# A change to a kernel

A Trainium2 kernel in Tile. Each change is traced through the code before it is run; then its result is given, and at the end why.

## The inputs

From the reference program:

~~~python
D_MODEL = 1024
BATCH = 1
SEQ = 2048
DEPTH = 1
MIX_WIDTH = D_MODEL
RWKV_WIDTH = MIX_WIDTH // 2
RWKV_HEAD_DIM = 64
RWKV_HEADS = RWKV_WIDTH // RWKV_HEAD_DIM
RWKV_DECAY_LORA = 64
RWKV_AAA_LORA = 64
RWKV_GATE_LORA = 128
RWKV_GN_EPS = 64e-5
GLA_WIDTH = MIX_WIDTH - RWKV_WIDTH
GLA_HEADS = 4
GLA_DV = GLA_WIDTH // GLA_HEADS
GLA_DK = GLA_DV // 2
GLA_KEY_WIDTH = GLA_HEADS * GLA_DK
GLA_GATE_LORA = 16
GLA_GATE_TEMP = 16.0
GLA_CHUNK = 64
CONV_WIDTH = 3
PLE_DIM = 256
D_FF = -(-8 * D_MODEL // (3 * 256)) * 256
NORM_EPS = 1e-6
RWKV_SPLITS = (RWKV_WIDTH, 2 * RWKV_WIDTH, 3 * RWKV_WIDTH,
               3 * RWKV_WIDTH + 2 * RWKV_DECAY_LORA,
               3 * RWKV_WIDTH + 2 * RWKV_DECAY_LORA + RWKV_AAA_LORA)
RWKV_IN_WIDTH = RWKV_SPLITS[-1] + RWKV_GATE_LORA
GLA_SPLITS = (2 * GLA_KEY_WIDTH + GLA_WIDTH, 2 * GLA_KEY_WIDTH + 2 * GLA_WIDTH)
GLA_IN_WIDTH = GLA_SPLITS[-1] + 2 * GLA_GATE_LORA
IN_WIDTH = RWKV_IN_WIDTH + GLA_IN_WIDTH
~~~

The reference program's inputs, by name, type and shape:

~~~text
x: float32 [1, 2048, 1024]
p: float32 [1, 1, 2048, 256]
norm_mix_pre: float32 [1, 1024]
norm_mix_post: float32 [1, 1024]
norm_ffn_pre: float32 [1, 1024]
norm_ffn_post: float32 [1, 1024]
norm_ple: float32 [1, 1024]
w_in: float32 [1, 1024, 3424]
rwkv_mu: float32 [1, 1856]
rwkv_w0: float32 [1, 2, 512]
rwkv_w_up: float32 [1, 2, 64, 512]
rwkv_a0: float32 [1, 512]
rwkv_a_up: float32 [1, 64, 512]
rwkv_g_up: float32 [1, 128, 512]
rwkv_k_k: float32 [1, 512]
rwkv_k_a: float32 [1, 512]
rwkv_r_k: float32 [1, 8, 64]
rwkv_ln_w: float32 [1, 512]
rwkv_ln_b: float32 [1, 512]
gla_conv: float32 [1, 3, 1, 1024]
gla_a_up: float32 [1, 2, 16, 256]
gla_a_b: float32 [1, 2, 256]
gla_norm: float32 [1, 128]
w_out: float32 [1, 1024, 1024]
ffn_gate: float32 [1, 1024, 2816]
ffn_up: float32 [1, 1024, 2816]
ffn_down: float32 [1, 2816, 1024]
ple_proj: float32 [1, 256, 1024]
ple_gate: float32 [1, 1024, 1024]
ple_gate_b: float32 [1, 1024]
~~~

## The kernel

This version passes the check below. Parts that the changes do not touch are left out, as marked.

~~~python
from contextlib import ExitStack
import concourse.bass as bass
import concourse.tile as tile
from concourse import mybir
from concourse.masks import make_identity
F32 = mybir.dt.float32
F32R = mybir.dt.float32r
U8 = mybir.dt.uint8
BF16 = mybir.dt.bfloat16
AF = mybir.ActivationFunctionType
ALU = mybir.AluOpType
PSUM = bass.MemoryType.PSUM
DRAM = bass.MemoryType.DRAM
T = 2048
D = 1024
KT = 8
NQ = 4
TQ = 512
XW = TQ + 2
NFT = 27
DFF = 2816
NFF = DFF // 128
KAPPA = 0.6065306597126334
EPS = 1e-6
GN_EPS = 64e-5
FT_W, FT_AL, FT_G = 0, 1, 2
def ft_rkv(i, p):
    return 3 + 4 * i + p
FT_Q, FT_K, FT_V, FT_GG = 15, 17, 19, 23
PV_MU = 0
PV_W0 = 15
PV_A0 = 23
PV_KK = 27
PV_KA = 31
PV_RK = 35
PV_LNW = 39
PV_LNB = 43
PV_CONV = 47
PV_AB = 71
PV_GN = 75
NPV = 76
class K:
    pass
def mm3(nc, out, ah, al, bh, bl, start, stop, **kw):
    nc.tensor.matmul(out, ah, bh, start=start, stop=False, **kw)
    nc.tensor.matmul(out, ah, bl, start=False, stop=False, **kw)
    nc.tensor.matmul(out, al, bh, start=False, stop=stop, **kw)
def setup(ctx, tc, k):
    nc = tc.nc
    c = ctx.enter_context(tc.tile_pool(name="const", bufs=1))
    k.const = c
    k.ident = c.tile([128, 128], F32, name="ident")
    make_identity(nc, k.ident)
    k.pv = c.tile([128, NPV], F32, name="pv")
    nc.sync.dma_start(k.pv, k.a["pv"])
    k.dT = c.tile([128, 4, 2, 32], F32, name="dT")
def col(k, i, n=1):
    return k.pv[:, i:i + n]
def phase_a(ctx, tc, k):
    nc = tc.nc
    V, S, G = nc.vector, nc.scalar, nc.gpsimd
    pool = lambda name, bufs=1, **kw: ctx.enter_context(tc.tile_pool(name=name, bufs=bufs, **kw))
# ... lines 63 to 67 left out
    pp = pool("pa", 1)
# ... lines 69 to 72 left out
    mu1 = c.tile([128, 15], F32, name="mu1")
    V.tensor_scalar(mu1, col(k, PV_MU, 15), -1.0, 1.0, op0=ALU.mult, op1=ALU.add)
    muh = c.tile([128, 15], F32, name="muh")
    V.tensor_scalar(muh, col(k, PV_MU, 15), 0.5, None, op0=ALU.mult)
    w0h = c.tile([128, 8], F32, name="w0h")
    V.tensor_scalar(w0h, col(k, PV_W0, 8), 0.5, None, op0=ALU.mult)
    a0h = c.tile([128, 4], F32, name="a0h")
    V.tensor_scalar(a0h, col(k, PV_A0, 4), -0.5, None, op0=ALU.mult)
    kks = c.tile([128, 4], F32, name="kks")
    V.tensor_scalar(kks, col(k, PV_KK, 4), 0.7071067811865476, None, op0=ALU.mult)
    ka1 = c.tile([128, 4], F32, name="ka1")
    V.tensor_scalar(ka1, col(k, PV_KA, 4), -0.5, 1.0, op0=ALU.mult, op1=ALU.add)
    kah = c.tile([128, 4], F32, name="kah")
    V.tensor_scalar(kah, col(k, PV_KA, 4), -0.5, None, op0=ALU.mult)
    bo = c.tile([128, 128], F32, name="bo")
# ... lines 88 to 90 left out
    m64 = [c.tile([128, TQ], BF16, name=f"m64_{d}") for d in range(2)]
# ... lines 92 to 95 left out
    m128 = c.tile([128, TQ], BF16, name="m128")
    V.memset(m128, 1.0)
    v4 = m128.rearrange("p (c t) -> p c t", t=128)
    V.memset(v4[0:64, :, 0:1], 0.0)
    V.memset(v4[64:128, :, 127:128], 0.0)
    sg16 = c.tile([128, 1], F32, name="sg16")
    V.memset(sg16[0:64], 0.0625)
    V.memset(sg16[64:128], -0.0625)
    nmix = c.tile([128, D], F32, name="nmix")
    nc.sync.dma_start(nmix, a["norm_mix_pre"].to_broadcast([128, D]))
    wup = c.tile([128, 512], F32, name="wup")
    nc.sync.dma_start(wup, a["w_up"])
    aup = c.tile([96, 512], F32, name="aup")
    nc.sync.dma_start(aup, a["a_up"])
    gup = c.tile([128, 512], F32, name="gup")
    nc.sync.dma_start(gup, a["g_up"])
    msk = c.tile([128, 8, 128], U8, name="msk")
    mf = pp.tile([128, TQ], F32, tag="u", bufs=2, name="mf")[:, :128]
    mg = pp.tile([128, TQ], F32, tag="u", bufs=2, name="mg")[:, :128]
    LV = [64, 32, 16, 8, 4, 2, 1]
    V.tensor_copy(msk[:, 7, :], k.ident)
    prev = None
    for li, n in enumerate([128] + LV):
        nb = 128 // n
# ... lines 120 to 122 left out
        G.affine_select(v, v, pattern=[[-n, nb], [0, n]], compare_op=ALU.is_ge, fill=0.0, base=0, channel_multiplier=1)
        G.affine_select(v, v, pattern=[[n, nb], [0, n]], compare_op=ALU.is_gt, fill=0.0, base=n, channel_multiplier=-1)
        if li > 0:
            d = pp.tile([128, TQ], F32, tag="s", bufs=2, name="mdiff")[:, :128]
# ... lines 127 to 129 left out
    kz = [c.tile([128, TQ], F32, name=f"kz{li}") for li in range(7)]
    for li in range(7):
        G.memset(kz[li], 0.0)
    SF = c.tile([64, 4, 128], F32, name="SF")
    V.memset(SF, 0.0)
    def weights(ft):
        wr = wp.tile([128, KT, 128], F32, tag="wr", name="wr")
        nc.sync.dma_start(wr, a["w_in"][ft])
        wh = wp.tile([128, KT, 128], F32R, tag="wh", name="wh")
        S.copy(wh, wr)
        wl = wp.tile([128, KT, 128], F32R, tag="wl", name="wl")
        G.tensor_sub(wl, wr, wh.bitcast(F32))
        return wh, wl
    def make_xn(q):
        t0 = q * TQ
        xh = xp.tile([128, KT, XW], F32R, tag="xh", bufs=k.xbufs, name="xh")
        xl = xp.tile([128, KT, XW], F32R, tag="xl", bufs=k.xbufs, name="xl")
        for i in range(5):
            n = 128 if i < 4 else 2
            xt = xp.tile([128, D], F32, tag="xt", bufs=2, name="xt")
# ... lines 150 to 158 left out
            st = xp.tile([128, 2], F32, tag="st", bufs=4, name="st")
            jk = xp.tile([128, D], BF16, tag="jk", bufs=1, name="jk")
# ... lines 161 to 164 left out
            if i < 4:
                for g in range(2):
                    pt = ps2.tile([128, 512], F32, tag="ps2", name="pt")
# ... lines 168 to 173 left out
            else:
                pt = ps2.tile([128, 512], F32, tag="ps2", name="pt")
# ... lines 176 to 182 left out
    NB = [(0, 258), (258, 256)]
    def zmat(ft, x):
        wh, wl = weights(ft)
        xh, xl = x
        z = zp.tile([128, XW], F32, tag="z", name="z")
        for c0, n in NB:
            pz = ps.tile([128, 512], F32, tag="psz", name="pz")
            for j in range(KT):
                mm3(nc, pz[:, :n], wh[:, j], wl[:, j], xh[:, j, c0:c0 + n], xl[:, j, c0:c0 + n], j == 0, j == KT - 1)
            S.copy(z[:, c0:c0 + n], pz[:, :n])
        return z
    def mixed(z, i, out):
        s = pp.tile([128, TQ], F32, tag="s", bufs=2, name="s")
        G.tensor_add(s, z[:, 0:TQ], z[:, 2:TQ + 2])
        V.tensor_scalar(out, z[:, 1:TQ + 1], mu1[:, i:i + 1], None, op0=ALU.mult)
        V.scalar_tensor_tensor(out, s, muh[:, i:i + 1], out, op0=ALU.mult, op1=ALU.add)
        return out
    def tokmajor(f, dst):
        pt = ps2.tile([128, 512], F32, tag="ps2", name="pt")
        for j in range(4):
            nc.tensor.transpose(pt[:, 128 * j:128 * j + 128], f[:, 128 * j:128 * j + 128], k.ident)
        S.copy(dst, pt)
    def lora(q, x):
        tw = lp.tile([128, TQ], F32, tag="tw", name="tw")
        mixed(zmat(FT_W, x), 0, tw)
        S.activation(tw, tw, AF.Tanh)
        al = lp.tile([128, TQ], F32, tag="al", name="al")
        mixed(zmat(FT_AL, x), 1, al)
        sg = lp.tile([128, TQ], F32, tag="sg", name="sg")
        mixed(zmat(FT_G, x), 2, sg)
        S.activation(sg, sg, AF.Tanh, scale=0.5)
        V.tensor_scalar(sg, sg, 0.5, 0.5, op0=ALU.mult, op1=ALU.add)
        return tw, al, sg
    def rwkv_pair(q, p, x, lo):
# ... lines 217 to 219 left out
        t = lambda tag, bufs=1: pp.tile([128, TQ], F32, tag=tag, bufs=bufs, name=tag)
        cs = slice(p * 128, p * 128 + 128)
# ... lines 222 to 224 left out
        pg = ps2.tile([128, 512], F32, tag="ps2", name="pg")
# ... lines 226 to 236 left out
        pa = ps2.tile([128, 512], F32, tag="ps2", name="pa")
        nc.tensor.matmul(pa, aup[0:64, cs], al[0:64], start=True, stop=True)
        ta = t("ta")
        S.activation(ta, pa, AF.Tanh, bias=a0h[:, p:p + 1], scale=-0.5)
        sq = t("sq")
        S.activation(sq, kr, AF.Square, scale=col(k, PV_KK + p))
        pss = ps2.tile([128, 512], F32, tag="ps2", name="pss")
        nc.tensor.matmul(pss, bo, sq, start=True, stop=True)
        V.tensor_scalar(sq, pss, 1e-24, None, op0=ALU.max)
        S.activation(sq, sq, AF.Ln)
        S.activation(sq, sq, AF.Exp, scale=-0.5)
# ... lines 248 to 258 left out
        V.scalar_tensor_tensor(rk[h0], r[h0], rks[h0], P1[h0], op0=ALU.mult, op1=ALU.mult)
        V.scalar_tensor_tensor(rk[h1], r[h1], rks[h1], P0[h1], op0=ALU.mult, op1=ALU.mult)
        pb = ps2.tile([128, 512], F32, tag="ps2", name="pb")
        nc.tensor.matmul(pb, bo, rk, start=True, stop=True)
        bv = t("out", 2)
# ... lines 264 to 266 left out
        for d in range(2):
            pu = ps2.tile([128, 512], F32, tag="ps2", name="pu")
# ... lines 269 to 276 left out
            E = pp.tile([128, 8, 65], F32, tag="E", bufs=2, name="E")
# ... lines 278 to 282 left out
            st = pp.tile([128, 8, 2, 64], F32, tag="st", bufs=3, name="st")
# ... lines 284 to 286 left out
            st = pp.tile([128, 8, 2, 64], F32, tag="st", bufs=3, name="st")
# ... lines 288 to 290 left out
    def conv(z, i, out, eng):
        t = gp.tile([128, TQ], F32, tag="cv", bufs=1, name="cv")
        w = lambda j: col(k, PV_CONV + 8 * j + i)
        S.activation(t, z[:, 1:TQ + 1], AF.Identity, scale=w(1))
        V.scalar_tensor_tensor(t, z[:, 0:TQ], w(0), t, op0=ALU.mult, op1=ALU.add)
        V.scalar_tensor_tensor(t, z[:, 2:TQ + 2], w(2), t, op0=ALU.mult, op1=ALU.add)
        s = gp.tile([128, TQ], F32, tag="cs", bufs=2, name="cs")
        S.activation(s, t, AF.Tanh, scale=0.5)
        V.scalar_tensor_tensor(out, s, 1.0, t, op0=ALU.add, op1=ALU.mult)
    def gla(q, x, al):
        ts_ = slice(q * TQ, q * TQ + TQ)
        t = lambda tag, bufs=1, n=TQ: gp.tile([128, n], F32, tag=tag, bufs=bufs, name=tag)
        for i in range(2):
            ab = gp.tile([128, 2, TQ], F32, tag="ab", name="ab")
            bx = gp.tile([128, 2, TQ], F32, tag="bx", name="bx")
            for hh in range(2):
                h = 2 * i + hh
                pg = ps2.tile([128, 512], F32, tag="ps2", name="pgl")
# ... lines 309 to 341 left out
    def gla_head(q, h, b, q2, k2, vt):
        t = lambda tag, bufs=1: gp.tile([128, TQ], F32, tag=tag, bufs=bufs, name=tag)
        F_, B_ = slice(0, 64), slice(64, 128)
# ... lines 345 to 347 left out
        S.activation(qh, b, AF.Exp, scale=sg16)
# ... lines 349 to 353 left out
        S.activation(kh, kh, AF.Exp, scale=0.0625)
# ... lines 355 to 357 left out
        kt = t("kt", 1)
        tokmajor(kh, kt)
        sc = t("sc", 2)
        for li in (7, 0, 1, 2, 3, 4, 5, 6):
            pl = ps2.tile([128, 512], F32, tag="ps2", name="pl")
# ... lines 363 to 385 left out
            if li == 7:
                V.tensor_tensor(w4(sc), w4(pl), mk7, op=ALU.mult)
            else:
                V.copy_predicated(w4(sc), mk, w4(pl))
        po = ps2.tile([128, 512], F32, tag="ps2", name="po")
        pi = ps2.tile([128, 512], F32, tag="ps2", name="pi")
        for j in range(4):
            js = slice(128 * j, 128 * j + 128)
            nc.tensor.matmul(pi[:, js], kt[:, js], vt[:, js], start=True, stop=True)
        ib = t("ot", 1)
        S.copy(ib[B_], pi[B_])
        nc.sync.dma_start(k.d["ib"][h, :, 4 * q:4 * q + 4], w4(ib)[B_])
        for j in range(4):
            js = slice(128 * j, 128 * j + 128)
            nc.tensor.matmul(po[:, js], sc[:, js], vt[:, js], start=True, stop=False)
            nc.tensor.matmul(po[:, js], qh[F_, js], SF[:, h, :], start=False, stop=True)
            V.scalar_tensor_tensor(SF[:, h, :], SF[:, h, :], k.dec[F_, h, 4 * q + j:4 * q + j + 1], pi[F_, js], op0=ALU.mult, op1=ALU.add)
        ot = t("ot", 1)
        S.activation(ot, po, AF.Copy, scale=1.0 / 64.0)
        nc.sync.dma_start(k.d["o"][q * TQ:q * TQ + TQ, 128 * h:128 * h + 128].rearrange("(j p) f -> p j f", p=128), w4(ot))
    mk7 = k.ident.unsqueeze(1).to_broadcast([128, 4, 128])
    x = make_xn(0)
    for q in range(NQ):
# ... lines 409 to 420 left out
def phase_b(ctx, tc, k):
    nc = tc.nc
    V, S, G = nc.vector, nc.scalar, nc.gpsimd
    pool = lambda name, bufs=1, **kw: ctx.enter_context(tc.tile_pool(name=name, bufs=bufs, **kw))
    c = pool("cb")
    xp = pool("xb", 8)
    ip = pool("ib", 2)
    np_ = pool("nb", 1)
    sp = pool("sb", 2)
    yp = pool("yb", 1)
    ps = pool("psc", 4, space=PSUM)
    psf = pool("psf", 2, space=PSUM)
    mask = []
    for d in range(2):
        m = c.tile([128, 2, 64], F32, name=f"gm{d}")
        V.memset(m, 1.0)
        sgn = 1 if d == 0 else -1
        for hh in range(2):
            for b, op in ((0, ALU.is_gt), (1, ALU.is_ge)):
                v = m[64 * hh:64 * hh + 64, b, :]
                G.affine_select(v, v, pattern=[[sgn, 64]], compare_op=op, fill=0.0, base=0, channel_multiplier=-sgn)
        mask.append(m)
    i64 = c.tile([128, 64], F32, name="i64")
    V.tensor_copy(i64[0:64], k.ident[0:64, 0:64])
    V.tensor_copy(i64[64:128], k.ident[64:128, 64:128])
    NW = 2
    wpi = []
    for i in range(NW):
        w = c.tile([128, 2, 4, 128], F32, name=f"wpi{i}")
        V.memset(w, 0.0)
        V.tensor_copy(w[64:128, 0, :, 64:128], i64[64:128].unsqueeze(1).to_broadcast([64, 4, 64]))
        V.tensor_copy(w[0:64, 1, :, 0:64], i64[0:64].unsqueeze(1).to_broadcast([64, 4, 64]))
        wpi.append(w)
    ubd = [c.tile([128, 32, 128], F32, name=f"ubd{i}") for i in range(1)]
    for u in ubd:
        G.memset(u, 0.0)
    HR = [slice(0, 64), slice(64, 128)]
    adt = []
    for i in range(2):
        ad = c.tile([128, 8, 2, 64], F32, name=f"ad{i}")
        for h in range(2):
            V.tensor_copy(ad[HR[h], :, h, :], i64[HR[h]].unsqueeze(1).to_broadcast([64, 8, 64]))
        adt.append(ad)
    wi = ai = 0
    rows = lambda h, b: slice(64 * h + 32 * b, 64 * h + 32 * b + 32)
    cA, cJ = (2, 3), (0, 5)
    orders = (range(4), range(3, -1, -1))
    def grams(p, d):
        lst = np_.tile([128, 32, 32], F32, tag="lst", name="lst")
        X = {}
        for gi in orders[d]:
            cs = slice(8 * gi, 8 * gi + 8)
            ar = ip.tile([128, 8, 2, 64], F32, tag="ar", name="ar")
            nc.sync.dma_start(ar, k.d["ar"][p, d, :, cs])
            bk = ip.tile([128, 8, 2, 64], F32, tag="bk", name="bk")
            nc.sync.dma_start(bk, k.d["bk"][p, d, :, cs])
            x = xp.tile([128, 8, 6, 64], F32, tag="x", name="x")
            X[gi] = x
            for c4 in range(2):
                sl = slice(4 * c4, 4 * c4 + 4)
                for h in range(2):
                    pg = ps.tile([128, 4, 2, 64], F32, tag="ps", name="pg")
                    for j in range(4):
                        nc.tensor.matmul(pg[:, j], bk[HR[h], 4 * c4 + j], ar[HR[h], 4 * c4 + j], start=True, stop=True)
                    o = x[:, sl, 2:0:-1, :] if h == 0 else x[:, sl, 3:5, :]
                    V.tensor_tensor(o, pg, mask[d].unsqueeze(1).to_broadcast([128, 4, 2, 64]), op=ALU.mult)
                pt = ps.tile([128, 4, 2, 64], F32, tag="ps", name="pt")
                for j in range(4):
                    nc.tensor.transpose(pt[:, j], bk[:, 4 * c4 + j], k.ident)
                for h in range(2):
                    S.copy(x[:, sl, cJ[h], :], pt[:, :, h, :])
            for h in range(2):
                for b in range(2):
                    S.copy(lst[rows(h, b), cs, :], x[rows(h, b), :, cA[h], 32 * b:32 * b + 32])
        return X, lst
    def inverse(p, d, X, lst):
        f, g = (0, 1) if d == 0 else (1, 0)
        L = np_.tile([128, 32, 32], F32, tag="L", name="L")
        V.transpose(L, lst.rearrange("p c t -> p t c"))
        U = np_.tile([128, 32, 32], F32, tag="U", name="U")
        V.tensor_copy(U, L)
        tmp = np_.tile([128, 256], F32, tag="tmp", name="tmp")
        E = k.sube
        for s in range(1, 31):
            n = 31 - s
            tv = tmp[:, :n * s].rearrange("p (t u) -> p t u", u=s)
            if d == 0:
                lc, ur, uo = L[:, s + 1:32, s:s + 1], U[:, s:s + 1, 0:s], U[:, s + 1:32, 0:s]
            else:
                q = 31 - s
                lc, ur, uo = L[:, 0:q, q:q + 1], U[:, q:q + 1, q + 1:32], U[:, 0:q, q + 1:32]
            E.tensor_tensor(tv, lc.to_broadcast([128, n, s]), ur.to_broadcast([128, n, s]), op=ALU.mult)
            E.tensor_tensor(uo, uo, tv, op=ALU.add)
        V.memset(U.rearrange("p t s -> p (t s)")[:, 0:1024:33], 1.0)
        ub = ubd[0]
        for h in range(2):
            for b in range(2):
                r = rows(h, b)
                V.transpose(ub[r, :, 64 * h + 32 * b:64 * h + 32 * b + 32].rearrange("p c t -> p t c"), U[r])
        for h in range(2):
            G.memset(ub[rows(h, g), :, 64 * h + 32 * f:64 * h + 32 * f + 32], 0.0)
        un = np_.tile([128, 32, 32], F32, tag="L", name="un")
        V.transpose(un.rearrange("p c s -> p s c"), U.rearrange("p t s -> p s t"))
        qs = np_.tile([128, 32, 32], F32, tag="qs", name="qs")
        for half in range(2):
            hs = slice(16 * half, 16 * half + 16)
            pq = ps.tile([128, 16, 32], F32, tag="ps", name="pq")
            for cc in range(16):
                ch = 16 * half + cc
                for h in range(2):
                    nc.tensor.matmul(pq[rows(h, g), cc], X[ch // 8][rows(h, f), ch % 8, cA[h], 32 * g:32 * g + 32], un[rows(h, f), ch], start=True, stop=True)
            for h in range(2):
                S.copy(qs[rows(h, g), hs], pq[rows(h, g)])
            pq = ps.tile([128, 16, 32], F32, tag="ps", name="pq")
            for cc in range(16):
                ch = 16 * half + cc
                for h in range(2):
                    gc = slice(64 * h + 32 * g, 64 * h + 32 * g + 32)
                    nc.tensor.matmul(pq[rows(h, f), cc], qs[rows(h, g), ch], ub[rows(h, g), ch, gc], start=True, stop=True)
            for h in range(2):
                gc = slice(64 * h + 32 * g, 64 * h + 32 * g + 32)
                S.copy(ub[rows(h, f), hs, gc], pq[rows(h, f)])
        return ub
    def vgroup(p, cs):
        sv = sp.tile([128, 2, 8, 64], F32, tag="sv", bufs=3, name="sv")
        nc.sync.dma_start(sv[64:128, 0], k.d["v"][2 * p, :, cs])
        nc.sync.dma_start(sv[0:64, 1], k.d["v"][2 * p + 1, :, cs])
        return sv
    def chain(p, d, X, ub, yacc):
        nonlocal wi, ai
        order = list(orders[d])
        gs = lambda gi: slice(8 * gi, 8 * gi + 8)
        SV = {order[0]: vgroup(p, gs(order[0]))}
        first = 0 if d == 0 else 7
        for h in range(2):
            V.memset(SV[order[0]][HR[h], h, first], 0.0)
        for n, gi in enumerate(order):
            cs = gs(gi)
            x = X[gi]
            if n < 3:
                SV[order[n + 1]] = vgroup(p, gs(order[n + 1]))
            for h in range(2):
                nc.sync.dma_start(x[HR[h], :, cA[h], :], k.d["ar"][p, d, HR[h], cs, 0, :])
            ad = adt[ai % 2]
            ai += 1
            for h in range(2):
                nc.sync.dma_start(ad[HR[h], :, 1 - h, :], k.d["ar"][p, d, HR[h], cs, 1, :])
            pf = [psf.tile([128, 8, 64], F32, tag=f"pf{h}", name="pf") for h in range(2)]
            for c4 in (range(2) if d == 0 else range(1, -1, -1)):
                sl = slice(4 * c4, 4 * c4 + 4)
                pt = ps.tile([128, 4, 128], F32, tag="ps", name="pt1")
                for j in range(4):
                    nc.tensor.transpose(pt[:, j], x[:, 4 * c4 + j, 2:4, :], k.ident)
                t1 = sp.tile([128, 4, 128], F32, tag="t1", name="t1")
                S.copy(t1, pt)
                pw = ps.tile([128, 4, 128], F32, tag="ps", name="pw")
                for j in range(4):
                    nc.tensor.matmul(pw[:, j], ub[:, 8 * gi + 4 * c4 + j], t1[:, j], start=True, stop=True)
                w = wpi[wi % NW]
                wi += 1
                for h in range(2):
                    S.copy(w[HR[h], h], pw[HR[h]])
                H = []
                for h in range(2):
                    ph = ps.tile([128, 4, 128], F32, tag="ps", name="ph")
                    for j in range(4):
                        nc.tensor.matmul(ph[:, j], w[:, h, j], x[:, 4 * c4 + j, 4 * h:4 * h + 2, :], start=True, stop=True)
                    Ht = sp.tile([128, 4, 128], F32, tag=f"H{h}", name="Ht")
                    V.tensor_tensor(Ht[HR[h]], ph[HR[h]], ad[HR[h], sl].rearrange("p c b t -> p c (b t)"), op=ALU.add)
                    S.copy(Ht[HR[1 - h]], ph[HR[1 - h]])
                    H.append(Ht)
                for j in (range(4) if d == 0 else range(3, -1, -1)):
                    ch = 8 * gi + 4 * c4 + j
                    nx = ch + 1 if d == 0 else ch - 1
                    for h in range(2):
                        nc.tensor.matmul(pf[h][:, 4 * c4 + j], H[h][:, j], SV[gi][:, h, ch % 8], start=True, stop=True)
                        if 0 <= nx < 32:
                            dc = k.dT[HR[h], p, d, ch:ch + 1]
                            if h == 0:
                                V.tensor_scalar(SV[nx // 8][HR[h], h, nx % 8], pf[h][HR[h], 4 * c4 + j], dc, None, op0=ALU.mult)
                            else:
                                S.activation(SV[nx // 8][HR[h], h, nx % 8], pf[h][HR[h], 4 * c4 + j], AF.Copy, scale=dc)
            for h in range(2):
                r = HR[1 - h]
                if d == 0:
                    S.copy(yacc[r, cs], pf[h][r])
                else:
                    V.tensor_tensor(yacc[r, cs], yacc[r, cs], pf[h][r], op=ALU.add)
    def groupnorm(yacc, pp, slot):
        st = yp.tile([128, 32, 3], F32, tag="gst", bufs=2, name="gst")
        V.tensor_reduce(st[:, :, 0], yacc, axis=mybir.AxisListType.X, op=ALU.add)
        V.tensor_scalar(st[:, :, 0], st[:, :, 0], 1.0 / 64, None, op0=ALU.mult)
        V.tensor_tensor(yacc, yacc, st[:, :, 0:1].to_broadcast([128, 32, 64]), op=ALU.subtract)
        for gi in range(4):
            cs = slice(8 * gi, 8 * gi + 8)
            sq = yp.tile([128, 8, 64], F32, tag="sq", bufs=1, name="sq")
            S.activation(sq, yacc[:, cs], AF.Square)
            V.tensor_reduce(st[:, cs, 1], sq, axis=mybir.AxisListType.X, op=ALU.add)
        V.tensor_scalar(st[:, :, 1], st[:, :, 1], 1.0 / 64, GN_EPS, op0=ALU.mult, op1=ALU.add)
        G.tensor_tensor(st[:, :, 2], st[:, :, 1], k.mhalf.to_broadcast([128, 32]), op=ALU.pow)
        V.tensor_tensor(yacc, yacc, st[:, :, 2:3].to_broadcast([128, 32, 64]), op=ALU.mult)
        nc.sync.dma_start(k.d["yn"][pp, :, :, slot], yacc)
    def finish(pp):
        for gi in range(8):
            yn = yp.tile([128, 4, 2, 64], F32, tag="yn", bufs=2, name="yn")
            nc.sync.dma_start(yn, k.d["yn"][pp, :, 4 * gi:4 * gi + 4])
            pt = ps.tile([128, 4, 2, 64], F32, tag="ps", name="pty")
            for j in range(4):
                nc.tensor.transpose(pt[:, j], yn[:, j], k.ident)
            c0 = 256 * gi
            for h in range(2):
                kt = 2 * pp + h
                bv = ip.tile([128, 256], F32, tag="bvl", bufs=1, name="bvl")
                gg = ip.tile([128, 256], F32, tag="ggl", bufs=1, name="ggl")
                for u in range(2):
                    hd = 4 * pp + 2 * u + h
                    nc.sync.dma_start(bv[HR[u]], k.d["bv"][64 * hd:64 * hd + 64, c0:c0 + 256])
                    nc.sync.dma_start(gg[HR[u]], k.d["g"][64 * hd:64 * hd + 64, c0:c0 + 256])
                v4 = lambda ap: ap.rearrange("p (j t) -> p j t", t=64)
                V.scalar_tensor_tensor(v4(bv), pt[:, :, 1 - h, :], col(k, PV_LNW + kt), v4(bv), op0=ALU.mult, op1=ALU.add)
                V.scalar_tensor_tensor(bv, bv, col(k, PV_LNB + kt), gg, op0=ALU.add, op1=ALU.mult)
                nc.sync.dma_start(k.d["y"][kt, :, c0:c0 + 256], bv)
    units = [(p, d) for p in range(4) for d in range(2)]
    nxt = grams(*units[0])
    for i, (p, d) in enumerate(units):
        X, lst = nxt
        if d == 0:
            yacc = yp.tile([128, 32, 64], F32, tag="yacc", name="yacc")
        ub = inverse(p, d, X, lst)
        if i + 1 < len(units):
            nxt = grams(*units[i + 1])
        chain(p, d, X, ub, yacc)
        if d == 1:
            groupnorm(yacc, p // 2, p % 2)
            if p % 2 == 1:
                finish(p // 2)
def gla_tail(tc, k):
    nc = tc.nc
    V, S, G = nc.vector, nc.scalar, nc.gpsimd
    tp, ps = k.tail_pools
    B_ = slice(64, 128)
    def head(h):
        s = None
        for q in range(NQ - 1, -1, -1):
            qb = tp.tile([128, 512], F32, tag="qk", bufs=2, name="qb")
            nc.sync.dma_start(qb[B_], k.d["qb"][h, :, q * TQ:q * TQ + TQ])
            ib = tp.tile([128, 4, 128], F32, tag="qq", bufs=2, name="ibl")
            nc.sync.dma_start(ib[B_], k.d["ib"][h, :, 4 * q:4 * q + 4])
            o = tp.tile([128, 4, 128], F32, tag="f", bufs=2, name="ol")
            nc.sync.dma_start(o, k.d["o"][q * TQ:q * TQ + TQ, 128 * h:128 * h + 128].rearrange("(j p) f -> p j f", p=128))
            sg = tp.tile([128, 512], F32, tag="cs", bufs=2, name="sgl")
            nc.sync.dma_start(sg, k.d["sg"][128 * h:128 * h + 128, q * TQ:q * TQ + TQ])
            po = ps.tile([128, 4, 128], F32, tag="ps2", name="po")
            for j in range(3, -1, -1):
                if s is None:
                    s = tp.tile([128, 128], F32, tag="vt", bufs=2, name="sbt")
                    V.memset(s[B_], 0.0)
                nc.tensor.matmul(po[:, j], qb[B_, 128 * j:128 * j + 128], s[B_], start=True, stop=True)
                s2 = tp.tile([128, 128], F32, tag="vt", bufs=2, name="sbt")
                V.scalar_tensor_tensor(s2[B_], s[B_], k.dec[B_, h, 4 * q + j:4 * q + j + 1], ib[B_, j], op0=ALU.mult, op1=ALU.add)
                s = s2
            V.scalar_tensor_tensor(o, po, 1.0 / 64, o, op0=ALU.mult, op1=ALU.add)
            sq = tp.tile([128, 4, 128], F32, tag="cv", bufs=1, name="sqt")
            S.activation(sq, o, AF.Square)
            st = tp.tile([128, 8], F32, tag="stt", bufs=2, name="stt")
            V.tensor_reduce(st[:, 0:4], sq, axis=mybir.AxisListType.X, op=ALU.add)
            V.tensor_scalar(st[:, 0:4], st[:, 0:4], 1.0 / 128, EPS, op0=ALU.mult, op1=ALU.add)
            G.tensor_tensor(st[:, 4:8], st[:, 0:4], k.mhalf.to_broadcast([128, 4]), op=ALU.pow)
            V.tensor_tensor(o, o, st[:, 4:8].unsqueeze(2).to_broadcast([128, 4, 128]), op=ALU.mult)
            pt = ps.tile([128, 4, 128], F32, tag="ps2", name="pto")
            for j in range(4):
                nc.tensor.transpose(pt[:, j], o[:, j], k.ident)
            V.scalar_tensor_tensor(sg, pt.rearrange("p j t -> p (j t)"), k.gnh, sg, op0=ALU.mult, op1=ALU.mult)
            nc.sync.dma_start(k.d["y"][4 + h, :, q * TQ:q * TQ + TQ], sg)
    return head
def split(k, nc, pool, src, shape, tag, raw_tag, bufs=None, raw_bufs=None, lo=None):
    raw = pool.tile(shape, F32, tag=raw_tag, bufs=raw_bufs, name="raw")
    nc.sync.dma_start(raw, src)
    hi = pool.tile(shape, F32R, tag=tag + "h", bufs=bufs, name="whi")
    nc.scalar.copy(hi, raw)
    l = pool.tile(shape, F32R, tag=tag + "l", bufs=bufs, name="wlo")
    (lo or nc.gpsimd).tensor_sub(l, raw, hi.bitcast(F32))
    return hi, l
def rms_scale(k, nc, pool, src, n, tag):
    S, V, G = nc.scalar, nc.vector, nc.gpsimd
    st = pool.tile([128, 4], F32, tag=tag, bufs=4, name="rst")
    jk = pool.tile([128, 1024], BF16, tag="jk", bufs=1, name="jk")
    for i, s in enumerate(src):
        S.activation(jk[:, :s.shape[-1]], s, AF.Square, accum_out=st[:, i:i + 1])
    if len(src) == 2:
        V.tensor_add(st[:, 0:1], st[:, 0:1], st[:, 1:2])
    V.tensor_scalar(st[:, 2:3], st[:, 0:1], 1.0 / n, EPS, op0=ALU.mult, op1=ALU.add)
    G.tensor_tensor(st[:, 3:4], st[:, 2:3], k.mhalf, op=ALU.pow)
    return st[:, 3:4]
def transposed_split(k, nc, ps, src, kts, hi, lo, sl):
    for g in range(0, kts, 4):
        n = min(4, kts - g)
        pt = ps.tile([128, 512], F32, tag="ps", name="ptr")
        for j in range(n):
            nc.tensor.transpose(pt[:, 128 * j:128 * j + 128], src[:, 128 * (g + j):128 * (g + j) + 128], k.ident)
        pv = pt[:, :128 * n].rearrange("p (j t) -> p j t", t=128)
        nc.scalar.copy(hi[:, g:g + n, sl], pv)
        nc.vector.tensor_sub(lo[:, g:g + n, sl], pv, hi[:, g:g + n, sl].bitcast(F32))
def hnorm(k, nc, pool, ps, h, nffn, hh, hl, sl):
    r = rms_scale(k, nc, pool, [h], D, "hst")
    hn = pool.tile([128, D], F32, tag="hn", bufs=1, name="hn")
    nc.vector.scalar_tensor_tensor(hn, h, r, nffn, op0=ALU.mult, op1=ALU.mult)
    transposed_split(k, nc, ps, hn, KT, hh, hl, sl)
TB = 1024
def phase_c(ctx, tc, k):
    nc = tc.nc
    V, S, G = nc.vector, nc.scalar, nc.gpsimd
    a = k.a
    big = ctx.enter_context(tc.tile_pool(name="big", bufs=1))
    cp = ctx.enter_context(tc.tile_pool(name="cc", bufs=1))
    bc = lambda pool, n: (lambda t: (nc.sync.dma_start(t, a[n].to_broadcast([128, D])), t)[1])(pool.tile([128, D], F32, name=n))
    nffn = bc(cp, "norm_ffn_pre")
    def big_pair():
        return [big.tile([128, KT, TB], F32R, tag=t, name=t) for t in ("bh", "bl")]
    hT = big_pair()
    ps = ctx.enter_context(tc.tile_pool(name="psC", bufs=8, space=PSUM))
    with ExitStack() as c2:
        w = c2.enter_context(tc.tile_pool(name="wo", bufs=1))
        p = c2.enter_context(tc.tile_pool(name="c1", bufs=2))
        npost = bc(w, "norm_mix_post")
        woh = w.tile([128, KT, D], F32R, name="woh")
        wol = w.tile([128, KT, D], F32R, name="wol")
        for j in range(KT):
            raw = p.tile([128, D], F32, tag="xr", bufs=2, name="wraw")
# ... lines 750 to 752 left out
        for tb in range(T // 256):
            yr = p.tile([128, KT, 256], F32, tag="yr", bufs=1, name="yr")
            nc.sync.dma_start(yr, k.d["y"][:, :, tb * 256:tb * 256 + 256].rearrange("k p t -> p k t"))
            yh = p.tile([128, KT, 256], F32R, tag="yh", name="yh")
            S.copy(yh, yr)
            yl = p.tile([128, KT, 256], F32R, tag="yl", name="yl")
            V.tensor_sub(yl, yr, yh.bitcast(F32))
            for u in range(2):
                t0 = tb * 256 + u * 128
                us = slice(u * 128, u * 128 + 128)
                pyo = [ps.tile([128, 512], F32, tag="ps", name="pyo") for _ in range(2)]
# ... lines 764 to 767 left out
                h = p.tile([128, D], F32, tag="h", name="h")
                x = p.tile([128, D], F32, tag="xr", name="xr")
# ... lines 770 to 778 left out
    with ExitStack() as c2:
        wp = c2.enter_context(tc.tile_pool(name="wf", bufs=3))
        hp = c2.enter_context(tc.tile_pool(name="hf", bufs=4))
        ap = c2.enter_context(tc.tile_pool(name="af", bufs=1))
        p = c2.enter_context(tc.tile_pool(name="c2", bufs=2))
        npost = bc(ap, "norm_ffn_post")
        nt = TB // 128
        acc = ap.tile([128, nt, D], F32, name="acc")
        GF = 2
        for blk in range(T // TB):
            if blk > 0:
                hT = big_pair()
                for i in range(nt):
                    t0 = blk * TB + 128 * i
                    h = p.tile([128, D], F32, tag="h", bufs=1, name="h")
                    nc.sync.dma_start(h, k.d["h"][t0:t0 + 128])
                    hnorm(k, nc, p, ps, h, nffn, hT[0], hT[1], slice(128 * i, 128 * i + 128))
            for fg in range(NFF // GF):
                hid, wd = [], []
                for f in range(GF * fg, GF * fg + GF):
                    gh, gl = split(k, nc, wp, a["ffn_gate"][f], [128, KT, 128], "w", "wr")
                    uh, ul = split(k, nc, wp, a["ffn_up"][f], [128, KT, 128], "w", "wr")
                    hh = hp.tile([128, TB], F32R, tag="hh", name="hh")
                    hl = hp.tile([128, TB], F32R, tag="hl", name="hl")
                    for b in range(TB // 512):
                        bs = slice(512 * b, 512 * b + 512)
                        pg = ps.tile([128, 512], F32, tag="ps", name="pg")
                        for j in range(KT):
                            mm3(nc, pg, gh[:, j], gl[:, j], hT[0][:, j, bs], hT[1][:, j, bs], j == 0, j == KT - 1)
                        pu = ps.tile([128, 512], F32, tag="ps", name="pu")
                        for j in range(KT):
                            mm3(nc, pu, uh[:, j], ul[:, j], hT[0][:, j, bs], hT[1][:, j, bs], j == 0, j == KT - 1)
                        sl = p.tile([128, 512], F32, tag="sl", name="sl")
# ... lines 812 to 817 left out
                for i in range(nt):
                    is_ = slice(128 * i, 128 * i + 128)
                    for c in range(2):
                        cs = slice(512 * c, 512 * c + 512)
                        pd = ps.tile([128, 512], F32, tag="ps", name="pd")
                        for j in range(GF):
                            mm3(nc, pd, hid[j][0][:, is_], hid[j][1][:, is_], wd[j][0][:, cs], wd[j][1][:, cs], j == 0, j == GF - 1)
                        if fg == 0:
                            S.copy(acc[:, i, cs], pd)
                        else:
                            V.tensor_add(acc[:, i, cs], acc[:, i, cs], pd)
            for i in range(nt):
                t0 = blk * TB + 128 * i
                h = p.tile([128, D], F32, tag="h", bufs=1, name="h")
                nc.sync.dma_start(h, k.d["h"][t0:t0 + 128])
                r = rms_scale(k, nc, p, [acc[:, i]], D, "fst")
                o = p.tile([128, D], F32, tag="hn", bufs=1, name="o")
                V.scalar_tensor_tensor(o, acc[:, i], r, npost, op0=ALU.mult, op1=ALU.mult)
                V.tensor_add(o, o, h)
                nc.sync.dma_start(k.d["h2"][t0:t0 + 128], o)
    with ExitStack() as c2:
        w = c2.enter_context(tc.tile_pool(name="wl", bufs=1))
        p = c2.enter_context(tc.tile_pool(name="c3", bufs=2))
# ... lines 841 to 843 left out
        for j in range(KT):
            raw = p.tile([128, D], F32, tag="wraw", bufs=2, name="wraw")
# ... lines 846 to 848 left out
        wph = w.tile([128, 2, D], F32R, name="wph")
        wpl = w.tile([128, 2, D], F32R, name="wpl")
        for j in range(2):
            raw = p.tile([128, D], F32, tag="wraw", bufs=2, name="wraw")
# ... lines 853 to 855 left out
        for i in range(T // 128):
            t0 = 128 * i
            h = p.tile([128, D], F32, tag="h", bufs=3, name="h")
            nc.sync.dma_start(h, k.d["h2"][t0:t0 + 128])
            pe = p.tile([128, 256], F32, tag="pe", name="pe")
            nc.sync.dma_start(pe, a["p"][t0:t0 + 128])
            hh = p.tile([128, KT, 128], F32R, tag="hh", name="hh")
            hl = p.tile([128, KT, 128], F32R, tag="hl", name="hl")
            transposed_split(k, nc, ps, h, KT, hh, hl, slice(0, 128))
            eh = p.tile([128, 2, 128], F32R, tag="eh", name="eh")
            el = p.tile([128, 2, 128], F32R, tag="el", name="el")
            transposed_split(k, nc, ps, pe, 2, eh, el, slice(0, 128))
            ge = p.tile([128, D], F32, tag="ge", name="ge")
            for c in range(2):
                cs = slice(512 * c, 512 * c + 512)
                pg = ps.tile([128, 512], F32, tag="ps", name="pg")
                for j in range(KT):
                    mm3(nc, pg, hh[:, j], hl[:, j], wgh[:, j, cs], wgl[:, j, cs], j == 0, j == KT - 1)
                pe_ = ps.tile([128, 512], F32, tag="ps", name="pe_")
# ... lines 875 to 883 left out
def consts(tc, k):
    nc = tc.nc
    k.mhalf = k.const.tile([128, 1], F32, name="mhalf")
    nc.vector.memset(k.mhalf, -0.5)
    k.one = k.const.tile([128, 1], F32, name="one")
    nc.vector.memset(k.one, 1.0)
    k.gnh = k.const.tile([128, 1], F32, name="gnh")
    nc.vector.tensor_scalar(k.gnh, col(k, PV_GN), 0.5, None, op0=ALU.mult)
    k.dec = k.const.tile([128, 4, 16], F32, name="dec")
DR = {
    "g": (512, T), "bv": (512, T), "sg": (512, T), "v": (8, 64, 32, 64), "ar": (4, 2, 128, 32, 2, 64), "bk": (4, 2, 128, 32, 2, 64),
    "qb": (4, 64, T), "ib": (4, 64, 16, 128), "o": (T, 512), "y": (8, 128, T), "yn": (2, 128, 32, 2, 64), "h": (T, D), "h2": (T, D),
}
def host_layout(I):
    import numpy as np
    f = lambda n: np.asarray(I[n])[0]
    A = {}
    A["x"] = np.ascontiguousarray(f("x"))
    w = f("w_in")
    cols = [w[:, 1536:1664], np.concatenate([w[:, 1664:1728], w[:, 3392:3424], np.zeros((1024, 32), w.dtype)], 1), w[:, 1728:1856]]
    cols += [w[:, 128 * i:128 * i + 128] for i in range(12)]
    cols += [w[:, 1856 + 128 * i:1984 + 128 * i] for i in range(12)]
    A["w_in"] = np.ascontiguousarray(np.stack([c.reshape(8, 128, 128).transpose(1, 0, 2) for c in cols]))
    z32 = np.zeros(64, w.dtype)
    mu = f("rwkv_mu")
    cp = lambda v: list(v.reshape(-1, 128))
    pv = [mu[1536:1664], np.concatenate([mu[1664:1728], z32]), mu[1728:1856]] + cp(mu[:1536])
    pv += cp(f("rwkv_w0")) + cp(f("rwkv_a0")) + cp(f("rwkv_k_k")) + cp(f("rwkv_k_a")) + cp(f("rwkv_r_k"))
    perm = lambda v: [np.concatenate([v.reshape(8, 64)[i], v.reshape(8, 64)[i + 2]]) for i in (0, 1, 4, 5)]
    pv += perm(f("rwkv_ln_w")) + perm(f("rwkv_ln_b"))
    pv += cp(f("gla_conv"))
    ab = f("gla_a_b").reshape(2, 4, 64)
    pv += [ab[:, h].reshape(128) for h in range(4)]
    pv += [f("gla_norm")]
    A["pv"] = np.ascontiguousarray(np.stack(pv, 1))
    A["norm_mix_pre"] = f("norm_mix_pre").reshape(1, 1024)
    A["w_up"] = np.ascontiguousarray(f("rwkv_w_up").reshape(128, 512))
    ga = f("gla_a_up").reshape(2, 16, 4, 64)
    bd = np.zeros((2, 16, 4, 2, 64), w.dtype)
    bd[0, :, :, 0] = ga[0]
    bd[1, :, :, 1] = ga[1]
    A["a_up"] = np.ascontiguousarray(np.concatenate([f("rwkv_a_up"), bd.reshape(32, 512)], 0))
    A["g_up"] = f("rwkv_g_up")
    wo = f("w_out")
    hd = lambda i: wo[64 * i:64 * i + 64]
    A["w_out"] = np.ascontiguousarray(np.stack([np.concatenate([hd(i), hd(i + 2)]) for i in (0, 1, 4, 5)] + [wo[128 * i:128 * i + 128] for i in range(4, 8)]))
    for n in ("ffn_gate", "ffn_up"):
        A[n] = np.ascontiguousarray(f(n).reshape(8, 128, NFF, 128).transpose(2, 1, 0, 3))
    A["ffn_down"] = f("ffn_down").reshape(NFF, 128, D)
    A["ple_gate"] = f("ple_gate").reshape(8, 128, D)
    A["ple_proj"] = f("ple_proj").reshape(2, 128, D)
    A["p"] = np.ascontiguousarray(np.asarray(I["p"])[0, 0])
    for n in ("norm_mix_post", "norm_ffn_pre", "norm_ffn_post", "norm_ple", "ple_gate_b"):
        A[n] = f(n).reshape(1, D)
    return A
def body(tc, k):
    with ExitStack() as ctx:
        setup(ctx, tc, k)
        consts(tc, k)
        dp = ctx.enter_context(tc.tile_pool(name="dram", bufs=1, space=DRAM))
        k.d = {n: dp.tile(list(s), F32, name="d_" + n) for n, s in DR.items()}
        k.what, k.xbufs, k.sube = "rg", 1, tc.nc.gpsimd
        with ExitStack() as c2:
            phase_a(c2, tc, k)
        with ExitStack() as c2:
            phase_b(c2, tc, k)
        with ExitStack() as c2:
            phase_c(c2, tc, k)
def kernel(**inputs):
    import numpy as np
    import concourse.bacc as _bacc
    from concourse.bass_utils import run_bass_kernel_spmd as _run
    A = host_layout(inputs)
    nc = _bacc.Bacc("TRN2", target_bir_lowering=False, num_devices=1)
    k = K()
    k.a = {n: nc.dram_tensor("in_" + n, v.shape, mybir.dt.from_np(v.dtype), kind="ExternalInput").ap() for n, v in A.items()}
    k.out = nc.dram_tensor("out_0", (T, D), F32, kind="ExternalOutput").ap()
    with tile.TileContext(nc) as tc:
        body(tc, k)
    r = _run(nc, [{"in_" + n: v for n, v in A.items()}], core_ids=[0])
    return np.asarray(r.results[0]["out_0"]).reshape(1, T, D)
~~~

## The check

Each version is built for the chip and then run in the instruction-level simulator with its race detector on. The run must end, and the outputs must be finite and agree with the reference within bounds. A version can fail by a data race, a semaphore race, a deadlock, NaN or inf, wrong values, a read of memory that it has not written, or a refusal by the build. The simulator fills memory that was never written with NaN and refuses most reads of bytes that still belong to an earlier tile. Tile gives a tile its slot at its first write; tiles of one tag take their slots in the order in which the code first writes them, while other ready work may be reordered; a deadlock over slots is found when the kernel is built.

## Change 1, to the kernel above

~~~diff
--- before.py
+++ after.py
@@ -457,9 +457,9 @@
     HR = [slice(0, 64), slice(64, 128)]
     adt = []
     for i in range(2):
-        ad = c.tile([128, 8, 2, 64], F32, name=f"ad{i}")
+        ad = c.tile([128, 4, 2, 64], F32, name=f"ad{i}")
         for h in range(2):
-            V.tensor_copy(ad[HR[h], :, h, :], i64[HR[h]].unsqueeze(1).to_broadcast([64, 8, 64]))
+            V.tensor_copy(ad[HR[h], :, h, :], i64[HR[h]].unsqueeze(1).to_broadcast([64, 4, 64]))
         adt.append(ad)
     wi = ai = 0
     rows = lambda h, b: slice(64 * h + 32 * b, 64 * h + 32 * b + 32)
@@ -521,7 +521,7 @@
             G.memset(ub[rows(h, g), :, 64 * h + 32 * f:64 * h + 32 * f + 32], 0.0)
         un = np_.tile([128, 32, 32], F32, tag="L", name="un")
         V.transpose(un.rearrange("p c s -> p s c"), U.rearrange("p t s -> p s t"))
-        qs = np_.tile([128, 32, 32], F32, tag="qs", name="qs")
+        qs = np_.tile([128, 32, 32], F32, tag="lst", name="qs")
         for half in range(2):
             hs = slice(16 * half, 16 * half + 16)
             pq = ps.tile([128, 16, 32], F32, tag="ps", name="pq")
@@ -561,13 +561,12 @@
                 SV[order[n + 1]] = vgroup(p, gs(order[n + 1]))
             for h in range(2):
                 nc.sync.dma_start(x[HR[h], :, cA[h], :], k.d["ar"][p, d, HR[h], cs, 0, :])
-            ad = adt[ai % 2]
-            ai += 1
-            for h in range(2):
-                nc.sync.dma_start(ad[HR[h], :, 1 - h, :], k.d["ar"][p, d, HR[h], cs, 1, :])
             pf = [psf.tile([128, 8, 64], F32, tag=f"pf{h}", name="pf") for h in range(2)]
             for c4 in (range(2) if d == 0 else range(1, -1, -1)):
-                sl = slice(4 * c4, 4 * c4 + 4)
+                ad = adt[ai % 2]
+                ai += 1
+                for h in range(2):
+                    nc.sync.dma_start(ad[HR[h], :, 1 - h, :], k.d["ar"][p, d, HR[h], 8 * gi + 4 * c4:8 * gi + 4 * c4 + 4, 1, :])
                 pt = ps.tile([128, 4, 128], F32, tag="ps", name="pt1")
                 for j in range(4):
                     nc.tensor.transpose(pt[:, j], x[:, 4 * c4 + j, 2:4, :], k.ident)
@@ -586,7 +585,7 @@
                     for j in range(4):
                         nc.tensor.matmul(ph[:, j], w[:, h, j], x[:, 4 * c4 + j, 4 * h:4 * h + 2, :], start=True, stop=True)
                     Ht = sp.tile([128, 4, 128], F32, tag=f"H{h}", name="Ht")
-                    V.tensor_tensor(Ht[HR[h]], ph[HR[h]], ad[HR[h], sl].rearrange("p c b t -> p c (b t)"), op=ALU.add)
+                    V.tensor_tensor(Ht[HR[h]], ph[HR[h]], ad[HR[h]].rearrange("p c b t -> p c (b t)"), op=ALU.add)
                     S.copy(Ht[HR[1 - h]], ph[HR[1 - h]])
                     H.append(Ht)
                 for j in (range(4) if d == 0 else range(3, -1, -1)):
@@ -606,54 +605,64 @@
                     S.copy(yacc[r, cs], pf[h][r])
                 else:
                     V.tensor_tensor(yacc[r, cs], yacc[r, cs], pf[h][r], op=ALU.add)
-    def groupnorm(yacc, pp, slot):
-        st = yp.tile([128, 32, 3], F32, tag="gst", bufs=2, name="gst")
-        V.tensor_reduce(st[:, :, 0], yacc, axis=mybir.AxisListType.X, op=ALU.add)
+            if d == 1:
+                groupnorm(p, gi, yacc)
+    def groupnorm(p, gi, yacc):
+        cs = slice(8 * gi, 8 * gi + 8)
+        y = yacc[:, cs]
+        st = yp.tile([128, 8, 3], F32, tag="gst", bufs=2, name="gst")
+        V.tensor_reduce(st[:, :, 0], y, axis=mybir.AxisListType.X, op=ALU.add)
         V.tensor_scalar(st[:, :, 0], st[:, :, 0], 1.0 / 64, None, op0=ALU.mult)
-        V.tensor_tensor(yacc, yacc, st[:, :, 0:1].to_broadcast([128, 32, 64]), op=ALU.subtract)
-        for gi in range(4):
-            cs = slice(8 * gi, 8 * gi + 8)
-            sq = yp.tile([128, 8, 64], F32, tag="sq", bufs=1, name="sq")
-            S.activation(sq, yacc[:, cs], AF.Square)
-            V.tensor_reduce(st[:, cs, 1], sq, axis=mybir.AxisListType.X, op=ALU.add)
+        V.tensor_tensor(y, y, st[:, :, 0:1].to_broadcast([128, 8, 64]), op=ALU.subtract)
+        sq = yp.tile([128, 8, 64], F32, tag="sq", bufs=1, name="sq")
+        S.activation(sq, y, AF.Square)
+        V.tensor_reduce(st[:, :, 1], sq, axis=mybir.AxisListType.X, op=ALU.add)
         V.tensor_scalar(st[:, :, 1], st[:, :, 1], 1.0 / 64, GN_EPS, op0=ALU.mult, op1=ALU.add)
-        G.tensor_tensor(st[:, :, 2], st[:, :, 1], k.mhalf.to_broadcast([128, 32]), op=ALU.pow)
-        V.tensor_tensor(yacc, yacc, st[:, :, 2:3].to_broadcast([128, 32, 64]), op=ALU.mult)
-        nc.sync.dma_start(k.d["yn"][pp, :, :, slot], yacc)
-    def finish(pp):
-        for gi in range(8):
-            yn = yp.tile([128, 4, 2, 64], F32, tag="yn", bufs=2, name="yn")
-            nc.sync.dma_start(yn, k.d["yn"][pp, :, 4 * gi:4 * gi + 4])
+        G.tensor_tensor(st[:, :, 2], st[:, :, 1], k.mhalf.to_broadcast([128, 8]), op=ALU.pow)
+        rs = st[:, :, 2:3].to_broadcast([128, 8, 64])
+        if p % 2 == 0:
+            V.tensor_tensor(y, y, rs, op=ALU.mult)
+            nc.sync.dma_start(k.d["yn"][p // 2, :, cs], y)
+            return
+        pp = p // 2
+        yn = yp.tile([128, 8, 2, 64], F32, tag="yn", bufs=1, name="yn")
+        nc.sync.dma_start(yn[:, :, 0], k.d["yn"][pp, :, cs])
+        V.tensor_tensor(yn[:, :, 1], y, rs, op=ALU.mult)
+        c0 = 512 * gi
+        bg = []
+        for h in range(2):
+            bv = ip.tile([128, 512], F32, tag="bvl", name="bvl")
+            gg = ip.tile([128, 512], F32, tag="ggl", name="ggl")
+            for u in range(2):
+                hd = 4 * pp + 2 * u + h
+                nc.sync.dma_start(bv[HR[u]], k.d["bv"][64 * hd:64 * hd + 64, c0:c0 + 512])
+                nc.sync.dma_start(gg[HR[u]], k.d["g"][64 * hd:64 * hd + 64, c0:c0 + 512])
+            bg.append((bv, gg))
+        v4 = lambda ap: ap.rearrange("p (j t) -> p j t", t=64)
+        for b in range(2):
             pt = ps.tile([128, 4, 2, 64], F32, tag="ps", name="pty")
             for j in range(4):
-                nc.tensor.transpose(pt[:, j], yn[:, j], k.ident)
-            c0 = 256 * gi
+                nc.tensor.transpose(pt[:, j], yn[:, 4 * b + j], k.ident)
             for h in range(2):
-                kt = 2 * pp + h
-                bv = ip.tile([128, 256], F32, tag="bvl", bufs=1, name="bvl")
-                gg = ip.tile([128, 256], F32, tag="ggl", bufs=1, name="ggl")
-                for u in range(2):
-                    hd = 4 * pp + 2 * u + h
-                    nc.sync.dma_start(bv[HR[u]], k.d["bv"][64 * hd:64 * hd + 64, c0:c0 + 256])
-                    nc.sync.dma_start(gg[HR[u]], k.d["g"][64 * hd:64 * hd + 64, c0:c0 + 256])
-                v4 = lambda ap: ap.rearrange("p (j t) -> p j t", t=64)
-                V.scalar_tensor_tensor(v4(bv), pt[:, :, 1 - h, :], col(k, PV_LNW + kt), v4(bv), op0=ALU.mult, op1=ALU.add)
-                V.scalar_tensor_tensor(bv, bv, col(k, PV_LNB + kt), gg, op0=ALU.add, op1=ALU.mult)
-                nc.sync.dma_start(k.d["y"][kt, :, c0:c0 + 256], bv)
+                v = v4(bg[h][0][:, 256 * b:256 * b + 256])
+                V.scalar_tensor_tensor(v, pt[:, :, 1 - h, :], col(k, PV_LNW + 2 * pp + h), v, op0=ALU.mult, op1=ALU.add)
+        for h in range(2):
+            bv, gg = bg[h]
+            V.scalar_tensor_tensor(bv, bv, col(k, PV_LNB + 2 * pp + h), gg, op0=ALU.add, op1=ALU.mult)
+            nc.sync.dma_start(k.d["y"][2 * pp + h, :, c0:c0 + 512], bv)
     units = [(p, d) for p in range(4) for d in range(2)]
-    nxt = grams(*units[0])
+    gr = [grams(*units[0]), grams(*units[1])]
+    ub = inverse(*units[0], *gr[0])
     for i, (p, d) in enumerate(units):
-        X, lst = nxt
+        X = gr[i][0]
+        if i + 1 < len(units):
+            ub2 = inverse(*units[i + 1], *gr[i + 1])
         if d == 0:
             yacc = yp.tile([128, 32, 64], F32, tag="yacc", name="yacc")
-        ub = inverse(p, d, X, lst)
-        if i + 1 < len(units):
-            nxt = grams(*units[i + 1])
         chain(p, d, X, ub, yacc)
-        if d == 1:
-            groupnorm(yacc, p // 2, p % 2)
-            if p % 2 == 1:
-                finish(p // 2)
+        ub = ub2
+        if i + 2 < len(units):
+            gr.append(grams(*units[i + 2]))
 def gla_tail(tc, k):
     nc = tc.nc
     V, S, G = nc.vector, nc.scalar, nc.gpsimd
@@ -892,7 +901,7 @@
     k.dec = k.const.tile([128, 4, 16], F32, name="dec")
 DR = {
     "g": (512, T), "bv": (512, T), "sg": (512, T), "v": (8, 64, 32, 64), "ar": (4, 2, 128, 32, 2, 64), "bk": (4, 2, 128, 32, 2, 64),
-    "qb": (4, 64, T), "ib": (4, 64, 16, 128), "o": (T, 512), "y": (8, 128, T), "yn": (2, 128, 32, 2, 64), "h": (T, D), "h2": (T, D),
+    "qb": (4, 64, T), "ib": (4, 64, 16, 128), "o": (T, 512), "y": (8, 128, T), "yn": (2, 128, 32, 64), "h": (T, D), "h2": (T, D),
 }
 def host_layout(I):
     import numpy as np
@@ -958,7 +967,7 @@
     k = K()
     k.a = {n: nc.dram_tensor("in_" + n, v.shape, mybir.dt.from_np(v.dtype), kind="ExternalInput").ap() for n, v in A.items()}
     k.out = nc.dram_tensor("out_0", (T, D), F32, kind="ExternalOutput").ap()
-    with tile.TileContext(nc) as tc:
+    with tile.TileContext(nc, schedule_with_timeline_sim=True) as tc:
         body(tc, k)
     r = _run(nc, [{"in_" + n: v for n, v in A.items()}], core_ids=[0])
     return np.asarray(r.results[0]["out_0"]).reshape(1, T, D)
~~~

### Trace

1. The hunks in order.
- `adt`: `ad` goes from [128, 8, 2, 64] to [128, 4, 2, 64], and the identity fill goes from 8 chunks to 4.
- `inverse`: `qs` moves from tag "qs" to tag "lst" in pool `np_`.
- `chain`: the `ad` choice and its two loads move into the `c4` loop, and the add reads `ad[HR[h]]` whole.
- `groupnorm` works per group from inside `chain`. `finish` is folded in, `yn` and `bvl`/`ggl` change shape and buffering, and DRAM `yn` loses its slot dimension.
- The unit loop runs two `grams` before the first `inverse`, and `inverse` of unit i+1 before `chain` of unit i.
- `TileContext` gets `schedule_with_timeline_sim=True`.

2. `ad`. Is the right half loaded? For d=0, gi=0, c4=0 the load takes chunks 0 to 3. For gi=1, c4=1 it takes 12 to 15, and for gi=3, c4=1 it takes 28 to 31. For d=1 the first trip is gi=3, c4=1, again 28 to 31. `ad[HR[h]]` is [64, 4, 2, 64], rearranged to [64, 4, 128], which matches `ph[HR[h]]`. The identity sits in `[:, h]` and the load fills `[:, 1 - h]`, so they are disjoint. `adt` has two tiles and `ai` steps once per c4. The load of trip n+2 overwrites what trip n read, and Tile tracks that WAR on the persistent tile. Closed.

3. Per-group normalisation. Is `yacc` final for the group? In d=1 the `tensor_tensor(yacc[r, cs], ...)` for both h precedes `groupnorm(p, gi, yacc)`, and d=0 wrote all four groups in the previous `chain`. The sum runs over the last axis of 64, so groups are independent. `st` is [128, 8, 3] and its columns 0, 1 and 2 are each written before they are read. The pow on gpsimd touches only SBUF.

4. Pair assembly. Even p writes `k.d["yn"][p // 2, :, cs]`, shape [128, 8, 64], from `y`. Odd p loads that into `yn[:, :, 0]` and computes `yn[:, :, 1]`. For gi=3, b=1 the transposes read `yn[:, 4..7]`, which are chunks 28 to 31. The bv columns are c0 = 1536 plus 256 to 511, which is 64 times 28 onward. The transpose output `pt[:, j]` is [128, 128], and four of them fill 2 KiB, one bank. `pt[:, :, 1 - h, :]` with kt = 2pp+h is the old mapping. Each half of `bv` and `gg` is loaded before it is read. The index work holds.

5. Space. `ad` saves 2 x 2048 bytes and the "qs" tag goes away (4096). `yn` stays at 4096 (one buffer of 4096 against two of 2048). `bvl` and `ggl` go from 1024 to 2 x 2048 each, plus 6144 in all. `gst` shrinks. The net is below the old total.

6. Slots of tag "x". Do two `grams` fit? `xp` has 8 buffers, and two units take 4 each. `grams(*units[2])` is written after `chain` of unit 0, the last reader of unit 0's four. Later units follow the same pattern. This closes.

7. Slots of tag "lst". `np_` is `pool("nb", 1)`, so the tag has one slot. The code's first-write order is lst0 (`grams` of unit 0), lst1 (`grams` of unit 1), qs0 (`inverse` of unit 0), then qs1 in `inverse` of unit 1, followed by lst2. Can lst1 get the slot? It needs lst0 released, and lst0's only reader is `V.transpose(L, lst.rearrange(...))` of `inverse(0)`. That is later in the code but ready, and other ready work may be reordered, so this alone need not block.

8. Can qs0 get the slot? Its first write is `S.copy(qs[rows(h, g), hs], pq[rows(h, g)])` at half 0. It needs lst1 released. The only reader of lst1 is the transpose into L of `inverse(1)`, call it L1. So qs0 waits for the write of L1.

9. Can L1 be written? Tag "L" also has one slot and is shared with `un`. The first-write order is L0, un0, L1, un1. L1 needs un0 released. The readers of un0 are the matmuls `un[rows(h, f), ch]` of both halves, including half 1 with ch = 16 to 31. So L1 waits for half 1's first product, call its PSUM tile pqA1.

10. Can pqA1 be written before qs0? In `inverse(0)` the "ps" tiles are pqA0, pqB0 (half 0), then pqA1, pqB1 (half 1). Tiles of one tag are first written in code order, so pqA1 comes after pqB0. The first matmul of pqB0 has `qs[rows(h, g), ch]` as operand, so it needs the half 0 copy into qs0. Four "ps" buffers do not help, because the order between pqB0 and pqA1 remains.

11. The ring: qs0 waits for the release of lst1, that waits for L1, L1 waits for the release of un0, that waits for pqA1, pqA1 follows pqB0, and pqB0 reads qs0. No reordering allowed by the tags opens it. Before the change, `qs` had its own slot and `grams` of the next unit came after `inverse`, so lst1 was never between lst0 and qs0.

12. The remaining place is `ub`. `ubd` still holds one tile (`for i in range(1)`) and `inverse` still takes `ub = ubd[0]`. At i=0, `ub2 = inverse(*units[1], ...)` is issued before `chain` of unit 0, which then multiplies with `ub[:, 8 * gi + ...]`. Tile keeps program order on that tile, so `chain(0)` would read unit 1's inverse. This repeats for units 0 to 6, while unit 7 reads its own. `ub2` is always bound, so there is no Python error. The result would be finite but wrong.

13. The scheduling flag. What it changes is not shown in the printed lines. The ring in step 11 comes from slots and data dependences rather than from modelled times, so the verdict does not rest on it.

14. Weighing. The slot ring among "lst", "L" and "ps" is certain on every schedule and is met when Tile allocates slots, before any value is computed. The overwritten `ubd[0]` is also certain, but it shows only in a run that ends. The forecast is a deadlock found at the build, with wrong values behind it.

Verdict before the run: it deadlocks (chance of passing: 2 in 100).

### Result

The version deadlocked.

~~~text
DeadlockException: Deadlock detected!
Tile bvl_15970 (needed by I-15972, InstDMACopy from kernel.py::638) is waiting for a slot of tag 'bvl' (without tag= or offset=, a tile's tag is its name) of pool 'ib' (bufs=2); all of that tag's slots are held by bvl_15823, bvl_15829.
Tile ggl_15971 (needed by I-15973, InstDMACopy from kernel.py::639) is waiting for a slot of tag 'ggl' (without tag= or offset=, a tile's tag is its name) of pool 'ib' (bufs=2); all of that tag's slots are held by ggl_15824, ggl_15830.
Tile ar_13699 (needed by I-13700, InstDMACopy from kernel.py::474) is waiting for a slot of tag 'ar' (without tag= or offset=, a tile's tag is its name) of pool 'ib' (bufs=2); all of that tag's slots are held by ar_13605, ar_13652.
Tile bk_13701 (needed by I-13702, InstDMACopy from kernel.py::476) is waiting for a slot of tag 'bk' (without tag= or offset=, a tile's tag is its name) of pool 'ib' (bufs=2); all of that tag's slots are held by bk_13607, bk_13654.
Tile sv_13399 (needed by I-13400, InstDMACopy from kernel.py::546) is waiting for a slot of tag 'sv' (without tag= or offset=, a tile's tag is its name) of pool 'sb' (bufs=3); all of that tag's slots are held by sv_13184, sv_13189, sv_13294.
Tile L_12968 (needed by I-12969, InstStreamTranspose from kernel.py::499) is waiting for a slot of tag 'L' (without tag= or offset=, a tile's tag is its name) of pool 'nb' (bufs=1); all of that tag's slots are held by un_12825.
Tile qs_12827 (needed by I-12861, InstTensorCopy from kernel.py::533) is waiting for a slot of tag 'lst' of pool 'nb' (bufs=1); all of that tag's slots are held by lst_12564.
If the tiles on a line above must be live at the same time, raise bufs= for their tag or give some of them another tag.
  line 970, in kernel: with tile.TileContext(nc, schedule_with_timeline_sim=True) as tc:
~~~

## Trying a fix

Step 11's ring is the message's: `qs_12827` waits on `lst_12564`, `L_12968` on `un_12825`; the other lines queue behind. The repair needs `qs` written before the next `lst`, and for step 12 writes to `ubd[0]` after `chain`, hence a split `inverse`.

~~~diff
--- before.py
+++ after.py
@@ -494,6 +494,5 @@
                     S.copy(lst[rows(h, b), cs, :], x[rows(h, b), :, cA[h], 32 * b:32 * b + 32])
         return X, lst
-    def inverse(p, d, X, lst):
-        f, g = (0, 1) if d == 0 else (1, 0)
+    def inverse(d, lst):
         L = np_.tile([128, 32, 32], F32, tag="L", name="L")
         V.transpose(L, lst.rearrange("p c t -> p t c"))
@@ -513,4 +512,7 @@
             E.tensor_tensor(uo, uo, tv, op=ALU.add)
         V.memset(U.rearrange("p t s -> p (t s)")[:, 0:1024:33], 1.0)
+        return U
+    def assemble(d, X, U):
+        f, g = (0, 1) if d == 0 else (1, 0)
         ub = ubd[0]
         for h in range(2):
@@ -652,14 +654,16 @@
             nc.sync.dma_start(k.d["y"][2 * pp + h, :, c0:c0 + 512], bv)
     units = [(p, d) for p in range(4) for d in range(2)]
-    gr = [grams(*units[0]), grams(*units[1])]
-    ub = inverse(*units[0], *gr[0])
+    gr = [grams(*units[0])]
+    ub = assemble(units[0][1], gr[0][0], inverse(units[0][1], gr[0][1]))
+    gr.append(grams(*units[1]))
     for i, (p, d) in enumerate(units):
         X = gr[i][0]
         if i + 1 < len(units):
-            ub2 = inverse(*units[i + 1], *gr[i + 1])
+            U = inverse(units[i + 1][1], gr[i + 1][1])
         if d == 0:
             yacc = yp.tile([128, 32, 64], F32, tag="yacc", name="yacc")
         chain(p, d, X, ub, yacc)
-        ub = ub2
+        if i + 1 < len(units):
+            ub = assemble(units[i + 1][1], gr[i + 1][0], U)
         if i + 2 < len(units):
             gr.append(grams(*units[i + 2]))
~~~

The order becomes lst0, qs0, lst1, qs1, lst2, and L0, un0, L1, un1; every reuse waits only for readers written earlier. The recursion into `U` stays ahead of `chain`, while `ubd[0]` is rewritten after its readers. One `U` slot suffices, because `assemble` of the unit before precedes it. No space is added. What remains is the risk in the unproven per-group normalisation and the scheduling flag. Chance of passing: 85 in 100.

The patched version passed the check.

The patched version passes; it was not run on a chip. The patch cures the ring for the check and also the overwrite of `ubd[0]`, though no run tested either part alone. "The repair needs" is too strong for the ring: a tag of its own for `qs` would open it too. "Queue behind" is likely, not shown. Given up: unit 1's `grams` ahead of the first `inverse`, and the `assemble` part ahead of `chain`.

## Why change 1 failed

The deciding rule, from the check's text, is that tiles of a one-slot tag take the slot in code order of first write. Each takes it after the earlier tile's last use, so an order is safe when that use does not itself wait, directly or through other tiles, for the later tile. Before the change `qs` had a tag of its own, and each unit's `inverse` stood before the next unit's `grams`.

On a chip the ring has no counterpart: the build stops and no program exists.

On a chip. The build stops while the instructions are being ordered, so no program exists and nothing reaches a chip.

The trace in hindsight. Steps 7 to 11 decided it. Step 5's sum recounts to 4096 + 4096 saved against 6144 added, before the smaller `gst`. Step 10's order between "ps" tiles rests on the tag rule rather than on a line of the message.

Step 12 named a second fault, the early rewrite of `ubd[0]`. It stands in the failing code but no run reached it. The patched version does not have it, because `assemble` writes `ub` only after `chain(p, d, X, ub, yacc)`. Step 13's doubt about the scheduling flag stays outside the cause: the patched version keeps the flag and passes.

To carry over. When a tile moves to another tag, or its first write moves in the code, list that tag's first writes in the new code order. For each tile that finds all the slots taken, check that a slot can come free without a use that depends, directly or through other tiles, on the waiting tile.
